# A change to a kernel

A Trainium2 kernel in raw Bass. Each change is traced through the code before it is run; then its result is given, and at the end why.

## The inputs

From the reference program:

~~~python
D_MODEL = 1024
BATCH = 1
SEQ = 256
DEPTH = 2
D_POOL = D_MODEL // 2
POOL_WINDOWS = (2, 4, 8, 16)
N_POOL_GROUPS = len(POOL_WINDOWS)
POOL_GROUP = D_POOL // N_POOL_GROUPS
D_ATTN = D_MODEL // 2
HEAD_DIM = 64
N_HEADS = D_ATTN // HEAD_DIM
DILATED_PATTERNS = ((128, 1), (512, 4), (2048, 16))
Q_BLOCK = 128
D_IN = D_POOL + 3 * D_ATTN
D_FF = 2816
N_EXPERTS = 8
TOP_K = 2
D_FF_EXPERT = 3584
EPS = 1e-6
N_DENSE = (DEPTH + 1) // 2
N_MOE = DEPTH // 2
D_MIX = D_MODEL
N_HEADS_A = 4
N_HEADS_B = 4
N_HEADS_C = D_MIX // HEAD_DIM - N_HEADS_A - N_HEADS_B
ROPE_DIM = HEAD_DIM // 4
ROPE_THETA = 500000.0
MOBA_BLOCK = 256
MOBA_TOPK = 3
DSA_TOPK = 256
IDX_HEADS = 8
IDX_DIM = 64
N_MOD = 9
RMS_EPS = 1e-6
NEG = -1e30
D_IN_2 = sum(SPLIT_SIZES)
_drawn_inputs = setup_inputs
def setup_inputs(seed=0):
    out = dict(first_inputs(seed))
    for name, value in second_inputs(seed + 1).items():
        if name != "x":
            out[name + "_2"] = value
    return out
def setup_inputs(seed=0):
    import zlib
    import numpy as np
    out = dict(_drawn_inputs(seed))
    spreads = {}
    factors = {'b_ada_2': 2.671, 'norm_g_2': 2.771, 'qk_g_2': 8.0, 'out_g_2': 4.263}
    for name, (base, spread) in spreads.items():
        noise = np.random.default_rng([zlib.crc32(name.encode()), seed]).standard_normal(out[name].shape)
        drawn = base * np.exp(spread * noise) if base else spread * noise
        out[name] = __import__('jax').numpy.asarray(drawn.astype(out[name].dtype))
    for name, factor in factors.items():
        out[name] = (out[name] * factor).astype(out[name].dtype)
    return out
~~~

## The kernel

This version passes the check below. Parts that the changes do not touch are left out, as marked.

~~~python
from contextlib import ExitStack
import concourse.bass as bass
import numpy as np
from concourse import mybir
P = 128
T = 256
D = 1024
KB = D // P
TT = T // P
D_FF = 2816
D_FFX = 3584
NE = 8
NS = 4
TILE = 3072
FB = TILE // KB // P
COLS = FB * P
HD = 64
N_MOD = 9
EPS = 1e-6
# ... lines 20 to 22 left out
MODB = N_MOD * KB
# ... lines 24 to 32 left out
ADA_PER = 2 * MODB // 4
ADA_SLOTS = 4
ADA_FFN = (0, 2, 3, 4)
MOD_BATCH = {5: 1, 6: 2, 7: 2, 8: 3, 9: 4, 10: 4}
STREAM = [IN1, OUTP, FF, IN1, OUTP, NE * FX] + [FF, IN2, OUTP, FF] * 2
STARTS = [sum(STREAM[:i]) for i in range(len(STREAM) + 1)]
N_TILES = STARTS[-1]
# ... lines 40 to 45 stand in the diff
CONST = {}
_at = 0
# ... lines 48 to 52 left out
    _at += _w
N_CONST = _at
# ... lines 55 to 64 stand in the diff
    ALU = mybir.AluOpType
    ACT = mybir.ActivationFunctionType
    AX = mybir.AxisListType.X
    ctx = ExitStack()
    with ctx:
        def sb(name, shape, dtype=fp32):
            return ctx.enter_context(nc.sbuf_tensor(name, shape, dtype))
        def sem(name):
            return ctx.enter_context(nc.semaphore(name))
        w_parts = sb("w_parts", [P, 2, 2, TILE], fp32r)
        w_hi, w_lo = w_parts[:, 0], w_parts[:, 1]
        ring = sb("ring", [P, NS, TILE])
        xT = sb("xT", [P, KB, T])
        hT = sb("hT", [P, KB, T])
        cat = hT
        a_hi = sb("a_hi", [P, KB, T], fp32r)
        a_lo = sb("a_lo", [P, KB, T], fp32r)
        sq = sb("sq", [P, KB, T])
        proj = sb("proj", [P, 21, T])
# ... lines 84 to 93 left out
        cat_sq = branch[:, 0:KB * T].rearrange("p (k t) -> p k t", k=KB)
# ... lines 95 to 98 left out
        norm_s = pT[:, 0:2, :, :].rearrange("p a k t -> p a (k t)")
# ... lines 100 to 115 left out
        wide = ctx.enter_context(nc.sbuf_tensor("wide", [P, 1], mybir.dt.int32))
        mod = sb("mod", [P, 2, MODB])
# ... lines 118 to 121 left out
        ones = sb("ones", [P, P])
        cst = sb("cst", [P, N_CONST])
        vec = sb("vec", [P, N_VEC])
# ... lines 125 to 129 left out
        def V(name, i=0, n=None):
            a, w = VEC[name]
            return vec[:, a + i:a + i + (n or 1)]
        ps = ctx.enter_context(nc.psum_tensor("ps", [P, 8, 512], fp32))
        Y = ps[:, 0:4, :].rearrange("p b (h t) -> p (b h) t", h=2)
        SS = ps[:, 6, :]
        tile_in = [sem(f"tile_in{s}") for s in range(NS)]
        tile_used = sem("tile_used")
        hi_ready = sem("hi_ready")
        split_ready = sem("split_ready")
        split_used = sem("split_used")
        ah_ready = sem("ah_ready")
        as_ready = sem("as_ready")
        ada_in = [sem(f"ada_in{s}") for s in range(ADA_SLOTS)]
# ... lines 144 to 146 left out
        loaded = sem("loaded")
        stored = sem("stored")
# ... lines 149 to 158 stand in the diff
        gu_ready = sem("gu_ready")
        sg_ready = sem("sg_ready")
        hid_ready = sem("hid_ready")
        in_ready = sem("in_ready")
        in_copied = sem("in_copied")
# ... lines 164 to 174 left out
        pt_copied = sem("pt_copied")
        o_ready = sem("o_ready")
# ... lines 177 to 183 stand in the diff
        route_exp_in = sem("route_exp_in")
        route_exp = sem("route_exp")
# ... lines 186 to 220 left out
        hid_top = sem("hid_top")
        mod_step = sem("mod_step")
# ... lines 223 to 229 stand in the diff
        root_ready = sem("root_ready")
        spread_ready = sem("spread_ready")
# ... lines 232 to 248 left out
        def after(engine, name, instruction):
            counts[name] += 1
            instruction.then_inc(chain[name], 1)
            engine.wait_ge(chain[name], counts[name])
# ... lines 253 to 257 left out
        UP = 2 * KB * P
# ... lines 259 to 264 left out
        UNITS_BEFORE = [0]
        for m in range(4):
            UNITS_BEFORE.append(UNITS_BEFORE[-1] + sum(in_units(m)))
        def up_part(c):
            return 2 * c - 1 if c else 0
# ... lines 270 to 283 left out
        def wait_unit(engine, m, u):
            i, last = unit_tile(m, u)
            if last:
# ... lines 287 to 292 stand in the diff
            for dst, src in ((vec[:, :], vectors), (xT[:, :, :], x_in), (cst[:, :], consts),
                             (wp[:, :, :], wpool), (wr[:, :, :], wrouter)):
                sp.dma_start(dst, src).then_inc(loaded, 16)
            def load(s, i):
                sp.dma_start(ring[:, s, :], wstream[i]).then_inc(tile_in[s], 16)
# ... lines 298 to 312 left out
        def _(pool):
            nc.gpsimd.memset(ones[:, :], 1.0).then_inc(const_set, 1)
# ... lines 315 to 317 left out
            pool.wait_ge(const_set, 4)
# ... lines 319 to 335 stand in the diff
                for i, step in enumerate((1, 2, 4, 8)):
                    dst = win[i % 2]
                    after(pool, "pool", nc.gpsimd.tensor_tensor(
                        dst[:, i:4, 16:16 + T], src[:, i:4, 16:16 + T],
                        src[:, i:4, 16 - step:16 - step + T], ALU.add))
                    after(pool, "pool", nc.gpsimd.tensor_scalar(
                        sq[:, i, 16:T], dst[:, i, 32:16 + T], 0.5 / step, None, ALU.mult))
                    after(pool, "pool", nc.gpsimd.tensor_tensor(
                        sq[:, i, 0:16], dst[:, i, 16:32], C("invcnt")[:, i * 16:(i + 1) * 16], ALU.mult))
                    src = dst
                nc.gpsimd.tensor_tensor(sq[:, 0:4, :], sq[:, 0:4, :], upad[:, :, 16:16 + T],
                                        ALU.subtract).then_inc(d_ready, 1)
            def softmax_units(m):
                for i in range(5):
                    if i < 4:
                        u, nk = 4 * m + i, P * (i % 2 + 1)
                        pool.wait_ge(max_ready, u + 1)
                        at = 16 * (u % 2)
                        nc.gpsimd.tensor_tensor(sm2[u % 2][:, :, 0:nk], sm2[u % 2][:, :, 0:nk],
                                                small[:, at:at + 4].unsqueeze(2).broadcast_to([P, 4, nk]),
                                                ALU.subtract).then_inc(sub_ready, 1)
                    if i > 0:
                        u, nk = 4 * m + i - 1, P * ((i - 1) % 2 + 1)
                        pool.wait_ge(rden_ready, u + 1)
                        at = 16 * (u % 2) + 8
                        nc.gpsimd.tensor_tensor(sm2[u % 2][:, :, 0:nk], sm2[u % 2][:, :, 0:nk],
                                                small[:, at:at + 4].unsqueeze(2).broadcast_to([P, 4, nk]),
                                                ALU.mult).then_inc(p_ready, 1)
            def ropes(m):
                n = len(PAIRS) * (m - 2)
                for i, (b, w) in enumerate(PAIRS):
                    pool.wait_ge(rot_ready, n + i + 1)
                    nc.gpsimd.tensor_tensor(proj[:, b:b + w, :], proj[:, b:b + w, :],
                                            C("cos").unsqueeze(1).broadcast_to([P, w, T]), ALU.mult)\
                        .then_inc(cos_ready, 1)
            def sticks(m):
                n = 8 * (m - 2)
                for h in range(9):
                    if h < 8:
                        pool.wait_ge(sp_ready, n + h + 1)
                        nc.gpsimd.tensor_tensor(st_d[:, h % 2, 2, :], st_d[:, h % 2, 0, :],
                                                C("strict"), ALU.mult).then_inc(spm_ready, 1)
                    if h > 0:
                        g = h - 1
# ... lines 380 to 421 stand in the diff
                            act.wait_ge(mod_done, MOD_BATCH[n])
                        shift = mod[:, (n - 5) // 3, 3 * ((n - 5) % 3) * KB + k:
# ... lines 424 to 429 stand in the diff
                    nc.scalar.activation(a_hi[:, k, :], src[:, k, :], ACT.Copy).then_inc(ah_ready, 1)
            def hi(stage, i, a, b):
                act.wait_ge(tile_in[(STARTS[stage] + i) % NS], 16 * ((STARTS[stage] + i) // NS + 1))
                q = SPLITS[stage] + i
                nc.scalar.activation(w_hi[:, q % 2, a:b], ring[:, (STARTS[stage] + i) % NS, a:b], ACT.Copy)\
                    .then_inc(hi_ready, 1)
            def hi_tile(stage, i):
                if i < STREAM[stage]:
                    q = SPLITS[stage] + i
                    if q >= 2:
                        act.wait_ge(split_used, q - 1)
                    for h in range(2):
                        hi(stage, i, h * TILE // 2, (h + 1) * TILE // 2)
# ... lines 443 to 445 left out
            def in_copies(m):
# ... lines 447 to 449 left out
                for b in range(feats):
                    wait_unit(act, m, b)
                    src = ps[:, u % 4, 0:T]
                    if m < 2 and b < 4:
                        dst, scale = upad[:, b, 16:16 + T], 1.0
                    else:
                        isq = (4 <= b < 8) if m < 2 else (13 <= b < 17)
                        dst, scale = proj[:, b, :], (HD ** -0.5 if isq else 1.0)
                    nc.scalar.activation(dst, src, ACT.Copy, scale=scale).then_inc(in_copied, 1)
                    u += 1
                    if b % FB == FB - 1:
# ... lines 461 to 470 stand in the diff
                    for tt in range(TT):
                        wait_unit(act, m, u - UNITS_BEFORE[m])
                        nc.scalar.activation(vtok[:, tt, at:at + w], ps[:, u % 4, 0:w], ACT.Copy)\
                            .then_inc(in_copied, 1)
# ... lines 475 to 479 left out
            def softmax_units(m, block0):
                for i in range(5):
# ... lines 482 to 486 left out
                    if i > 0:
# ... lines 488 to 497 left out
                        nc.scalar.activation(
                            cat[:, b:b + 2, tt * P:(tt + 1) * P],
                            ps[:, 4 + u % 2, 0:T].rearrange("p (b t) -> p b t", b=2), ACT.Copy)\
# ... lines 501 to 518 stand in the diff
            def mixer1(m):
# ... lines 520 to 527 left out
            def mixer2(m):
# ... lines 529 to 537 left out
                for h in range(9):
# ... lines 539 to 548 left out
                    if h > 0:
# ... lines 550 to 553 left out
                        nc.scalar.activation(st_d[:, g % 2, 3, :], st_d[:, g % 2, 1, :], ACT.Exp,
                                             scale=-1.0).then_inc(a_exp, 1)
                        if g % 2 and h >= 3:
# ... lines 557 to 574 stand in the diff
                def chunk(c, r=0, last=False):
# ... lines 576 to 610 left out
            def moe_first():
                act.wait_ge(split_used, SPLITS[MOE_STAGE])
                for n in range(2):
                    for half in range(2):
                        up_hi_half(n, 0, half)
                down_hi(0, 0)
# ... lines 617 to 671 left out
            def moe():
                act.wait_ge(wide_ready, 1)
                is_wide = nc.scalar.value_load(wide[0:1, 0:1], min_val=0, max_val=1)
                with nc.scalar.If(is_wide == 1):
# ... lines 676 to 688 stand in the diff
            for i in range(4):
                act.wait_ge(ht_ready, i + 1)
                nc.scalar.activation(htok[:, i // 2, (i % 2) * 512:(i % 2 + 1) * 512], ps[:, 4 + i % 2, :],
                                     ACT.Copy).then_inc(ht_copied, 1)
# ... lines 693 to 726 stand in the diff
                                                       ALU.mult, ALU.mult).then_inc(h_ready, 1)
                    elif n == 4:
                        nc.vector.scalar_tensor_tensor(xT[:, k, :], xT[:, k, :], V("final", k),
                                                       norm_s[:, 1, :], ALU.mult, ALU.mult)\
                            .then_inc(x_ready, 1)
                    else:
# ... lines 733 to 758 stand in the diff
                nc.vector.tensor_tensor(w_lo[:, q, a:b], ring[:, (STARTS[stage] + i) % NS, a:b],
                                        w_hi[:, q, a:b], ALU.subtract).then_inc(split_ready, 1)
                if free:
                    dve.wait_ge(split_ready, n + 1)
                    dve.sem_inc(tile_used, 1)
            def lo_tiles(stage, tiles):
# ... lines 765 to 776 stand in the diff
                        ins = nc.vector.scalar_tensor_tensor(xT[:, k, :], Y[:, k, :],
                                                             hg[:, gate, k:k + 1], xT[:, k, :],
                                                             ALU.mult, ALU.add)
                    ins.then_inc(x_ready, 1)
            def softmax_units(m, masks, mults, meanwhile=None):
                for i in range(5):
# ... lines 783 to 797 left out
                    if i > 0:
# ... lines 799 to 805 left out
                        after(dve, "dve", nc.vector.tensor_reduce(small[:, at + 4:at + 8], buf[:, :, 0:nk],
                                                                  AX, ALU.add))
                        nc.vector.reciprocal(small[:, at + 8:at + 12], small[:, at + 4:at + 8])\
# ... lines 809 to 820 stand in the diff
                    two = sq.rearrange("p (g k) t -> p g k t", g=2)
                    dve.wait_ge(csq_ready, m + 1)
                    after(dve, "dve", nc.vector.tensor_tensor(two[:, :, 0:2, :], two[:, :, 0:2, :],
# ... lines 824 to 835 stand in the diff
                    else:
                        g, root = V("out_g", (m - 2) * KB + k), Y[:, k, :]
# ... lines 838 to 844 stand in the diff
                lo(stage, j, h * TILE // 2, (h + 1) * TILE // 2, 2 * (SPLITS[stage] + j) + h, h == 1)
# ... lines 846 to 850 left out
            def mixer2(m):
# ... lines 852 to 858 stand in the diff
                    nc.vector.scalar_tensor_tensor(proj[:, b, :], proj[:, b, :],
# ... lines 860 to 990 left out
            def moe_first():
                for n in range(2):
                    for half in range(2):
                        up_lo_half(n, 0, half)
                down_lo(0, 0, xdown_first)
# ... lines 996 to 1046 left out
                def add(n_e, r, half, bank):
                    dve.wait_ge(ys_ready, r * 2 + (2 * n_e + half + 1))
                    x4 = xT[:, 4 * half:4 * half + 4, :]
                    dve.wait_ge(ys_added, r * 2 + (2 * n_e + half + 1))
                    nc.vector.tensor_tensor(x4, x4, ps[:, bank:bank + 2, :].rearrange("p b (h t) -> p (b h) t", h=2),
                                            ALU.add).then_inc(ys_added, 1)
# ... lines 1053 to 1139 left out
            def modulation(g):
# ... lines 1141 to 1144 left out
                for n in ((0,), (1, 2), (3,), (4, 5))[g]:
                    l, j = divmod(n, 3)
                    scale = mod[:, l, (3 * j + 1) * KB:(3 * j + 2) * KB]
                    nc.vector.scalar_tensor_tensor(gs[:, n, :], scale, 1.0, V("norm_g", n * KB, KB),
                                                   ALU.add, ALU.mult).then_inc(mod_step, 1)
                    nc.vector.tensor_scalar(hg[:, n, :], mod[:, l, (3 * j + 2) * KB:(3 * j + 3) * KB],
                                            1.0 if j == 1 else 0.5, None, ALU.mult).then_inc(mod_step, 1)
                if g == 0:
                    for i in range(0, 8):
                        nc.vector.tensor_scalar(qkg[:, i:i + 1], V("qk_g", i),
                                                HD ** -0.5 if i % 2 == 0 else 1.0, None, ALU.mult)\
# ... lines 1156 to 1186 stand in the diff
        def _(pe):
            mm = nc.tensor.matmul
            pe.wait_ge(loaded, 16 * 5)
            pe.wait_ge(const_set, 4)
            def mm3(o, stationary, moving, start, stop):
                mm(o, stationary[0], moving[0], start=start, stop=False, skip_group_check=True)
                mm(o, stationary[0], moving[1], start=False, stop=False, skip_group_check=True)
                return mm(o, stationary[1], moving[0], start=False, stop=stop, skip_group_check=True)
            def parts(stage, i, a, b):
                q = (SPLITS[stage] + i) % 2
                return w_hi[:, q, a:b], w_lo[:, q, a:b]
            def wait_half(stage, i, k):
                if k % (KB // 2) == 0:
                    pe.wait_ge(split_ready, 2 * (SPLITS[stage] + i) + k // (KB // 2) + 1)
# ... lines 1201 to 1226 stand in the diff
                        last = unit_tile(m, u - UNITS_BEFORE[m])[1]
                        ins.then_inc(split_used if last else in_ready, 1)
# ... lines 1229 to 1241 left out
            def outproj(m):
                stage = IN_STAGE[m] + 1
                for i in range(OUTP):
                    for b in range(min(FB, KB - i * FB)):
                        for k in range(KB):
                            if b == 0:
                                wait_half(stage, i, k)
                                if i == 0:
                                    wait_input(f"c{m}", k)
# ... lines 1251 to 1257 stand in the diff
                    pe.wait_ge(s_used, u)
                for h in range(4):
# ... lines 1260 to 1392 left out
            def ffn(f, n, norm_n):
# ... lines 1394 to 1409 stand in the diff
                    pe.wait_ge(split_ready, r * 2 + (2 * q0 + down_part(c, n) + 1))
                    for d in range(KB):
                        at = UP + d * P
# ... lines 1413 to 1418 stand in the diff
                for c in range(1, lead):
# ... lines 1420 to 1611 left out
def _proj_tiles(w):
    f = w.shape[1]
    n = -(-f // COLS)
    w = np.pad(w, ((0, 0), (0, n * COLS - f)))
# ... lines 1616 to 1626 stand in the diff
    return np.asarray(v).reshape(-1, P).T
# ... lines 1628 to 1630 left out
        at, w = CONST[name]
# ... lines 1632 to 1658 left out
    inv = np.float32(500000.0) ** (-np.arange(0, 16, 2, dtype=np.float32) / np.float32(16))
# ... lines 1660 to 1671 left out
def kernel(**inputs):
# ... lines 1673 to 1676 left out
    at = 0
    def add(tiles):
        nonlocal at
        stream[at:at + len(tiles)] = tiles
        at += len(tiles)
    for l in range(2):
        add(_proj_tiles(a["w_in"][l]))
        add(_proj_tiles(a["w_out"][l]))
        if l == 0:
# ... lines 1686 to 1692 stand in the diff
            w, np.cumsum([256, 256, 256, 256, 256, 256, 512, 64, 8, 512, 512]), axis=1)
# ... lines 1694 to 1701 left out
    cat_g = np.concatenate([np.concatenate([a["pool_scale"][l], a["attn_gain"][l]]) for l in range(2)])
# ... lines 1703 to 1709 stand in the diff
        "astream": astream,
# ... lines 1711 to 1725 left out
~~~

## The check

Each version is built for the chip and then run in the instruction-level simulator with its race detector on. The run must end, and the outputs must be finite and agree with the reference within bounds. A version can fail by a data race, a semaphore race, a deadlock, NaN or inf, wrong values, a read of memory that it has not written, or a refusal by the build. The simulator fills memory that was never written with NaN and refuses most reads of bytes that still belong to an earlier tile.

## Change 1, to the kernel above

~~~diff
--- before.py
+++ after.py
@@ -40,6 +40,8 @@
 IN_STAGE = (0, 3, 7, 11)
 FFN_STAGE = (2, 5, 6, 9, 10, 13)
 MOE_STAGE = 5
+HEADS = {0: 0, 1: 2, 2: 3, 5: 6, 6: 7, 7: 9, 8: 10, 9: 11, 10: 13}
+HEAD_AT = {n: i for i, n in enumerate(HEADS)}
 SPLITS = [STARTS[i] - (STREAM[MOE_STAGE] if i > MOE_STAGE else 0) for i in range(len(STREAM) + 1)]
 SPLIT_INPUTS = ["n0", "c0", "n1", "n2", "c1", "n5", "n6", "c2", "n7", "n8", "n9", "c3", "n10"]
 Y_STAGE = (1, 2, 4, 5, 6, 8, 9, 10, 12, 13)
@@ -55,10 +57,11 @@
 VEC = {}
 _at = 0
 for _n, _w in (("norm_mix", 2 * KB), ("norm_ffn", 2 * KB), ("final", KB), ("cat_g", 2 * KB),
-               ("norm_g", 6 * KB), ("out_g", 2 * KB), ("qk_g", 8), ("b_ada", 2 * MODB)):
+               ("norm_g", 6 * KB), ("out_g", 2 * KB), ("qk_g", 8), ("b_ada", 2 * MODB), ("eps", 1)):
     VEC[_n] = (_at, _w)
     _at += _w
 N_VEC = _at
+EPS_AT = VEC["eps"][0]
 def build(nc, x_in, wstream, astream, crow, wpool, wrouter, vectors, consts, out):
     fp32 = mybir.dt.float32
     fp32r = mybir.dt.float32r
@@ -149,10 +152,11 @@
         const_set = sem("const_set")
         x_ready = sem("x_ready")
         sq_ready = sem("sq_ready")
-        sqsum_ready = sem("sqsum_ready")
         csqsum_ready = sem("csqsum_ready")
         ss_ready = sem("ss_ready")
-        var_ready = sem("var_ready")
+        head_hi = sem("head_hi")
+        head_lo = sem("head_lo")
+        y_done = sem("y_done")
         std_ready = sem("std_ready")
         normed = sem("normed")
         h_ready = sem("h_ready")
@@ -177,7 +181,6 @@
         o_copied = sem("o_copied")
         csq_ready = sem("csq_ready")
         css_ready = sem("css_ready")
-        cvar_ready = sem("cvar_ready")
         cstd_ready = sem("cstd_ready")
         cat_ready = sem("cat_ready")
         logit_ready = sem("logit_ready")
@@ -223,7 +226,6 @@
         mod_done = sem("mod_done")
         qsq_ready = sem("qsq_ready")
         qss_ready = sem("qss_ready")
-        qvar_ready = sem("qvar_ready")
         qstd_ready = sem("qstd_ready")
         qk_ready = sem("qk_ready")
         rot_ready = sem("rot_ready")
@@ -287,6 +289,19 @@
                 engine.wait_ge(split_used, i + 1)
             else:
                 engine.wait_ge(in_ready, not_last[m, u])
+        def head_part(n, half):
+            wide = UP if HEADS[n] in FFN_STAGE else TILE
+            return slice(half * wide // 2, (half + 1) * wide // 2)
+        Y_COUNT = {}
+        done = 0
+        for stage in Y_STAGE:
+            if stage == MOE_STAGE:
+                continue
+            for k in range(KB):
+                last = k == KB - 1 or (stage not in FFN_STAGE and k % FB == FB - 1)
+                done += not last
+                Y_COUNT[stage, k] = (last, SPLITS[stage + 1] if stage in FFN_STAGE
+                                     else SPLITS[stage] + k // FB + 1) if last else (last, done)
         block = ctx.enter_context(nc.Block())
         @block.sync
         def _(sp):
@@ -319,17 +334,25 @@
             pool.wait_ge(loaded, 16 * 5)
             def row():
                 pool.dma_start(silu_row, crow).then_inc(crow_in, 16)
-            def ada_stream(g, more):
+            def ada_stream(g):
                 at = g * ADA_PER
                 for i in range(ADA_SLOTS):
                     if at:
                         pool.wait_ge(ada_used, at)
                     pool.dma_start(ada_w[:, i, :], astream[at + i]).then_inc(ada_in[i], 16)
-                with nc.gpsimd.Fori(1, more * ADA_PER // ADA_SLOTS) as r:
+                with nc.gpsimd.Fori(1, ADA_PER // ADA_SLOTS) as r:
                     for i in range(ADA_SLOTS):
                         pool.wait_ge(ada_used, r * ADA_SLOTS + (at + i - ADA_SLOTS + 1))
                         pool.dma_start(ada_w[:, i, :], astream[bass.ds(r * ADA_SLOTS + (at + i), 1), :, :]
                                        .rearrange("a p n -> p (a n)")).then_inc(ada_in[i], 16)
+            def head(n):
+                stage = HEADS[n]
+                s, q = STARTS[stage] % NS, SPLITS[stage] % 2
+                for half in range(2):
+                    at = head_part(n, half)
+                    pool.wait_ge(head_hi, 2 * HEAD_AT[n] + half + 1)
+                    nc.gpsimd.tensor_tensor(w_lo[:, q, at], ring[:, s, at], w_hi[:, q, at], ALU.subtract)\
+                        .then_inc(head_lo, 1)
             def windows(m):
                 pool.wait_ge(in_copied, UNITS_BEFORE[m] + 4)
                 src = upad
@@ -380,42 +403,61 @@
                         pool.wait_ge(a_exp, n + g + 1)
                         nc.gpsimd.tensor_tensor(st_d[:, g % 2, 3, :], st_d[:, g % 2, 3, :],
                                                 C("strict"), ALU.mult).then_inc(a_ready, 1)
-            for m in range(2):
-                windows(m)
-                softmax_units(m)
-                if m == 0:
-                    pool.wait_ge(as_ready, KB * (SPLIT_INPUTS.index("c0") + 1))
-                    row()
-                    ada_stream(0, 1)
+            head(0)
+            windows(0)
+            softmax_units(0)
+            head(1)
+            row()
+            ada_stream(0)
+            head(2)
+            windows(1)
+            softmax_units(1)
             pool.wait_ge(x_ready, KB * 4)
             row()
-            ada_stream(1, 1)
-            for m in range(2, 4):
-                ropes(m)
-                sticks(m)
-                softmax_units(m)
-                if m == 2:
-                    pool.wait_ge(as_ready, KB * (SPLIT_INPUTS.index("c2") + 1))
-                    row()
-                    ada_stream(2, 2)
+            head(5)
+            ada_stream(1)
+            head(6)
+            ropes(2)
+            sticks(2)
+            softmax_units(2)
+            head(7)
+            row()
+            ada_stream(2)
+            head(8)
+            ada_stream(3)
+            head(9)
+            ropes(3)
+            sticks(3)
+            softmax_units(3)
+            head(10)
         @block.scalar
         def _(act):
             act.wait_ge(loaded, 16 * 5)
             act.wait_ge(const_set, 4)
-            def norm(n, meanwhile=None):
-                for i in range(4):
+            def head(n, half):
+                stage, at = HEADS[n], head_part(n, half)
+                q = SPLITS[stage]
+                act.wait_ge(tile_in[STARTS[stage] % NS], 16 * (STARTS[stage] // NS + 1))
+                if q >= 2:
+                    act.wait_ge(split_used, q - 1)
+                nc.scalar.activation(w_hi[:, q % 2, at], ring[:, STARTS[stage] % NS, at], ACT.Copy)\
+                    .then_inc(head_hi, 1)
+            def norm(n):
+                if n in HEADS:
+                    head(n, 0)
+                for k in range(KB):
                     if n:
-                        act.wait_ge(x_ready, KB * (n - 1) + 2 * i + 2)
-                    nc.scalar.activation(sq[:, 2 * i:2 * i + 2, :], xT[:, 2 * i:2 * i + 2, :],
-                                         ACT.Square).then_inc(sq_ready, 1)
-                if meanwhile:
-                    meanwhile()
-                act.wait_ge(var_ready, n + 1)
-                nc.scalar.activation(norm_s[:, 0, :], norm_s[:, 0, :], ACT.Sqrt).then_inc(std_ready, 1)
-                if n < 5:
-                    if n < 3:
-                        split_input(f"n{n}", hT, h_ready, KB * n)
-                else:
+                        act.wait_ge(x_ready, KB * (n - 1) + k + 1)
+                    nc.scalar.activation(sq[:, k, :], xT[:, k, :], ACT.Square, scale=D ** -0.5)\
+                        .then_inc(sq_ready, 1)
+                act.wait_ge(ss_ready, n + 1)
+                nc.scalar.activation(norm_s[:, 0, :], SS[:, 0:T], ACT.Sqrt, bias=V("eps")).then_inc(std_ready, 1)
+                if n in HEADS:
+                    head(n, 1)
+                    act.sem_inc(hi_ready, 1 if HEADS[n] in FFN_STAGE else 2)
+                if n < 3:
+                    split_input(f"n{n}", hT, h_ready, KB * n)
+                elif n >= 5:
                     for k in range(KB):
                         act.wait_ge(normed, KB * (n - 5) + k + 1)
                         if k == 0:
@@ -424,6 +466,13 @@
                                     3 * ((n - 5) % 3) * KB + k + 1]
                         nc.scalar.activation(a_hi[:, k, :], sq[:, k, :], ACT.Identity, bias=shift)\
                             .then_inc(ah_ready, 1)
+                if n in HEADS:
+                    stage = HEADS[n]
+                    if stage in FFN_STAGE:
+                        act.wait_ge(split_used, SPLITS[stage])
+                        hi(stage, 1, 0, UP)
+                    else:
+                        hi_tile(stage, 1)
             def split_input(name, src, ready, before):
                 for k in range(KB):
                     act.wait_ge(ready, before + k + 1)
@@ -461,10 +510,11 @@
                         hi_tile(stage, b // FB + 2)
                     if m >= 2 and b == 8:
                         act.wait_ge(in_copied, UNITS_BEFORE[m] + 8)
-                        nc.scalar.activation(sq[:, :, :], proj[:, 0:8, :], ACT.Square).then_inc(qsq_ready, 1)
+                        nc.scalar.activation(sq[:, :, :], proj[:, 0:8, :], ACT.Square, scale=HD ** -0.5)\
+                            .then_inc(qsq_ready, 1)
                     if m >= 2 and b == 17:
-                        act.wait_ge(qvar_ready, m - 1)
-                        nc.scalar.activation(norm_s[0:16, 0, :], norm_s[0:16, 0, :], ACT.Sqrt)\
+                        act.wait_ge(qss_ready, m - 1)
+                        nc.scalar.activation(norm_s[0:16, 0, :], SS[0:16, 0:T], ACT.Sqrt, bias=vec[0:16, EPS_AT:EPS_AT + 1])\
                             .then_inc(qstd_ready, 1)
                 at = 0
                 for w in (IN1_V if m < 2 else IN2_V):
@@ -501,18 +551,19 @@
                             .then_inc(o_copied, 1)
                         if m >= 2 and tt == 1:
                             act.wait_ge(o_copied, u + 1)
-                            nc.scalar.activation(cat_sq[:, b:b + 2, :], cat[:, b:b + 2, :], ACT.Square)\
+                            nc.scalar.activation(cat_sq[:, b:b + 2, :], cat[:, b:b + 2, :], ACT.Square, scale=HD ** -0.5)\
                                 .then_inc(csq_ready, 1)
             def cat_norm(m):
                 if m < 2:
                     act.wait_ge(o_copied, 4 * (m + 1))
                     act.wait_ge(z_copied, 2 * (m + 1))
                     nc.scalar.activation(sq[:, :, :], cat[:, :, :], ACT.Square).then_inc(csq_ready, 1)
-                act.wait_ge(cvar_ready, m + 1)
+                act.wait_ge(css_ready, m + 1)
                 if m < 2:
-                    nc.scalar.activation(sq[:, 0:2, :], sq[:, 0:2, :], ACT.Sqrt).then_inc(cstd_ready, 1)
+                    nc.scalar.activation(sq[:, 0:2, :], SS.rearrange("p (b t) -> p b t", b=2), ACT.Sqrt,
+                                         scale=1.0 / 512, bias=V("eps")).then_inc(cstd_ready, 1)
                 else:
-                    nc.scalar.activation(norm_s[0:16, 0, :], norm_s[0:16, 0, :], ACT.Sqrt)\
+                    nc.scalar.activation(norm_s[0:16, 0, :], SS[0:16, 0:T], ACT.Sqrt, bias=vec[0:16, EPS_AT:EPS_AT + 1])\
                         .then_inc(cstd_ready, 1)
                 split_input(f"c{m}", cat, cat_ready, KB * m)
                 hi_outproj(IN_STAGE[m] + 1)
@@ -557,18 +608,14 @@
                             copy_sticks(m, (h - 1) // 2 - 1)
                 copy_sticks(m, 3)
                 act.wait_ge(co_copied, 4 * (m - 1))
-                nc.scalar.activation(cat_sq[:, 4:8, :], cat[:, 4:8, :], ACT.Square).then_inc(csq_ready, 1)
+                nc.scalar.activation(cat_sq[:, 4:8, :], cat[:, 4:8, :], ACT.Square, scale=HD ** -0.5)\
+                    .then_inc(csq_ready, 1)
                 softmax_units(m, 0)
                 cat_norm(m)
             def copy_sticks(m, pair):
                 act.wait_ge(co_ready, 8 * (m - 2) + 2 * pair + 2)
                 nc.scalar.activation(cat[:, 4 + pair, :], ps[:, 4 + pair % 2, 0:T], ACT.Copy)\
                     .then_inc(co_copied, 1)
-            def hi_first(f):
-                stage = FFN_STAGE[f]
-                for c in range(2):
-                    act.wait_ge(split_used, SPLITS[stage] + c - 1)
-                    hi(stage, c, 0, UP)
             def ffn(f, n):
                 base, stage = chunks_before(f), FFN_STAGE[f]
                 q0, i0 = SPLITS[stage], STARTS[stage]
@@ -676,13 +723,11 @@
                     moe_wide()
                 with nc.scalar.Else():
                     moe_fast()
-            def tiles_first(stage):
-                return lambda: [hi_tile(stage, i) for i in range(2)]
-            norm(0, tiles_first(0))
+            norm(0)
             mixer1(0)
-            norm(1, lambda: hi_first(0))
+            norm(1)
             ffn(0, FF)
-            norm(2, tiles_first(IN_STAGE[1]))
+            norm(2)
             mixer1(1)
             norm(3)
             moe_first()
@@ -693,34 +738,27 @@
             act.wait_ge(route_exp_in, 1)
             nc.scalar.activation(rt[:, 8, :, 0:1], rt[:, 7, :, 0:1], ACT.Exp).then_inc(route_exp, 1)
             moe()
-            norm(4, lambda: hi_first(2))
+            norm(4)
             for l in range(2):
-                norm(5 + 3 * l, (lambda: hi_first(4)) if l else None)
+                norm(5 + 3 * l)
                 ffn(2 + 2 * l, FF)
-                norm(6 + 3 * l, tiles_first(IN_STAGE[2 + l]))
+                norm(6 + 3 * l)
                 mixer2(2 + l)
-                norm(7 + 3 * l, lambda: hi_first(3 + 2 * l))
+                norm(7 + 3 * l)
                 ffn(3 + 2 * l, FF)
         @block.vector
         def _(dve):
             dve.wait_ge(loaded, 16 * 5)
             dve.wait_ge(const_set, 4)
-            def mean_eps(dst, src, inv, signal):
-                nc.vector.tensor_scalar(dst, src, inv, EPS, ALU.mult, ALU.add).then_inc(signal, 1)
-            def norm(n, meanwhile=None, later=None):
-                for i in range(1, 4):
-                    dve.wait_ge(sq_ready, 4 * n + i + 1)
-                    after(dve, "dve", nc.vector.tensor_tensor(sq[:, 0:2, :], sq[:, 0:2, :],
-                                                              sq[:, 2 * i:2 * i + 2, :], ALU.add))
-                nc.vector.tensor_tensor(sq[:, 0, :], sq[:, 0, :], sq[:, 1, :], ALU.add)\
-                    .then_inc(sqsum_ready, 1)
-                if meanwhile:
-                    meanwhile()
-                dve.wait_ge(ss_ready, n + 1)
-                mean_eps(norm_s[:, 0, :], SS[:, 0:T], 1.0 / D, var_ready)
+            def norm(n):
+                if n >= 5:
+                    s_at = lambda k: 3 * ((n - 5) % 3) * KB + k
+                    e = SPLIT_INPUTS.index(f"n{n}")
+                elif n < 3:
+                    e = SPLIT_INPUTS.index(f"n{n}")
                 dve.wait_ge(std_ready, n + 1)
                 after(dve, "dve", nc.vector.reciprocal(norm_s[:, 1, :], norm_s[:, 0, :]))
-                for k in range(KB):
+                def scaled(k):
                     if n < 4:
                         g = V("norm_ffn" if n % 2 else "norm_mix", (n // 2) * KB + k)
                         nc.vector.scalar_tensor_tensor(hT[:, k, :], xT[:, k, :], g, norm_s[:, 1, :],
@@ -733,26 +771,44 @@
                         nc.vector.scalar_tensor_tensor(sq[:, k, :], xT[:, k, :],
                                                        gs[:, n - 5, k:k + 1], norm_s[:, 1, :],
                                                        ALU.mult, ALU.mult).then_inc(normed, 1)
-                if n not in (3, 4):
-                    split_input(f"n{n}", hT if n < 3 else sq)
-                if later:
-                    later()
-            def split_input(name, src):
-                e = SPLIT_INPUTS.index(name)
-                n = int(name[1:])
+                def rest(k):
+                    dve.wait_ge(ah_ready, KB * e + k + 1)
+                    if n >= 5:
+                        dve.wait_ge(normed, KB * (n - 5) + k + 1)
+                        at = s_at(k)
+                        nc.vector.scalar_tensor_tensor(
+                            a_lo[:, k, :], sq[:, k, :], mod[:, (n - 5) // 3, at:at + 1], a_hi[:, k, :],
+                            ALU.add, ALU.subtract).then_inc(as_ready, 1)
+                    else:
+                        dve.wait_ge(h_ready, KB * n + k + 1)
+                        nc.vector.tensor_tensor(a_lo[:, k, :], hT[:, k, :], a_hi[:, k, :],
+                                                ALU.subtract).then_inc(as_ready, 1)
+                if n in (3, 4):
+                    for k in range(KB):
+                        scaled(k)
+                else:
+                    scaled(0)
+                    for k in range(1, KB):
+                        scaled(k)
+                        rest(k - 1)
+                    rest(KB - 1)
+                if n in HEADS:
+                    stage = HEADS[n]
+                    dve.wait_ge(head_lo, 2 * HEAD_AT[n] + 2)
+                    if stage in FFN_STAGE:
+                        dve.sem_inc(split_ready, 1)
+                        lo(stage, 1, 0, UP, 2 * SPLITS[stage] + 1, False)
+                    else:
+                        dve.sem_inc(split_ready, 2)
+                        dve.sem_inc(tile_used, 1)
+                        lo_tiles(stage, [1])
+            def split_cat(m):
+                e = SPLIT_INPUTS.index(f"c{m}")
                 for k in range(KB):
                     dve.wait_ge(ah_ready, KB * e + k + 1)
-                    if name[0] == "n" and n >= 5:
-                        dve.wait_ge(normed, KB * (n - 5) + k + 1)
-                        at = 3 * ((n - 5) % 3) * KB + k
-                        ins = nc.vector.scalar_tensor_tensor(
-                            a_lo[:, k, :], src[:, k, :], mod[:, (n - 5) // 3, at:at + 1], a_hi[:, k, :],
-                            ALU.add, ALU.subtract)
-                    else:
-                        dve.wait_ge(h_ready if name[0] == "n" else cat_ready, KB * n + k + 1)
-                        ins = nc.vector.tensor_tensor(a_lo[:, k, :], src[:, k, :], a_hi[:, k, :],
-                                                      ALU.subtract)
-                    ins.then_inc(as_ready, 1)
+                    dve.wait_ge(cat_ready, KB * m + k + 1)
+                    nc.vector.tensor_tensor(a_lo[:, k, :], cat[:, k, :], a_hi[:, k, :],
+                                            ALU.subtract).then_inc(as_ready, 1)
             def lo(stage, i, a, b, n, free):
                 dve.wait_ge(hi_ready, n + 1)
                 q = (SPLITS[stage] + i) % 2
@@ -765,12 +821,10 @@
                 for i in tiles:
                     for h in range(2):
                         lo(stage, i, h * TILE // 2, (h + 1) * TILE // 2, 2 * (SPLITS[stage] + i) + h, h == 1)
-            def lo_first(f, c):
-                stage = FFN_STAGE[f]
-                lo(stage, c, 0, UP, 2 * SPLITS[stage] + up_part(c), False)
             def residual(r, gate=None):
-                dve.wait_ge(split_used, SPLITS[Y_STAGE[r] + 1])
                 for k in range(KB):
+                    last, count = Y_COUNT[Y_STAGE[r], k]
+                    dve.wait_ge(split_used if last else y_done, count)
                     if gate is None:
                         ins = nc.vector.tensor_tensor(xT[:, k, :], xT[:, k, :], Y[:, k, :], ALU.add)
                     else:
@@ -809,12 +863,8 @@
                             .then_inc(rden_ready, 1)
                         if meanwhile and i < 4:
                             meanwhile(i)
-            def head_roots(sums_ready, n, var_ready_, std_ready_, meanwhile=None):
-                dve.wait_ge(sums_ready, n)
-                mean_eps(norm_s[0:16, 0, :], SS[0:16, 0:T], 1.0 / HD, var_ready_)
-                if meanwhile:
-                    meanwhile()
-                dve.wait_ge(std_ready_, n)
+            def head_roots(rooted, n):
+                dve.wait_ge(rooted, n)
                 nc.vector.reciprocal(norm_s[0:16, 1, :], norm_s[0:16, 0, :]).then_inc(root_ready, 1)
             def cat_norm(m):
                 if m < 2:
@@ -824,12 +874,10 @@
                                                               two[:, :, 2:4, :], ALU.add))
                     nc.vector.tensor_tensor(two[:, :, 0, :], two[:, :, 0, :], two[:, :, 1, :], ALU.add)\
                         .then_inc(csqsum_ready, 1)
-                    dve.wait_ge(css_ready, m + 1)
-                    mean_eps(sq[:, 0:2, :], SS.rearrange("p (b t) -> p b t", b=2), 1.0 / 512, cvar_ready)
                     dve.wait_ge(cstd_ready, m + 1)
                     after(dve, "dve", nc.vector.reciprocal(sq[:, 0:2, :], sq[:, 0:2, :]))
                 else:
-                    head_roots(css_ready, m + 1, cvar_ready, cstd_ready)
+                    head_roots(cstd_ready, m + 1)
                 for k in range(KB):
                     if m < 2:
                         g, root = V("cat_g", m * KB + k), sq[:, k // 4, :]
@@ -838,7 +886,7 @@
                         dve.wait_ge(spread_ready, KB // 2 * (2 * (m - 2) + 1) + k // 2 + 1)
                     nc.vector.scalar_tensor_tensor(cat[:, k, :], cat[:, k, :], g, root,
                                                    ALU.mult, ALU.mult).then_inc(cat_ready, 1)
-                split_input(f"c{m}", cat)
+                split_cat(m)
                 lo_tiles(IN_STAGE[m] + 1, range(2, OUTP))
             def lo_outproj(m, j, h):
                 stage = IN_STAGE[m] + 1
@@ -852,7 +900,8 @@
                 l = m - 2
                 tiles = STREAM[IN_STAGE[m]]
                 lo_tiles(IN_STAGE[m], range(2, 7))
-                head_roots(qss_ready, l + 1, qvar_ready, qstd_ready, lambda: lo_tiles(IN_STAGE[m], [7]))
+                lo_tiles(IN_STAGE[m], [7])
+                head_roots(qstd_ready, l + 1)
                 lo_tiles(IN_STAGE[m], range(8, tiles))
                 for b in range(8):
                     dve.wait_ge(spread_ready, KB * l + b // 2 + 1)
@@ -1156,31 +1205,28 @@
                             .then_inc(mod_step, 1)
                 dve.wait_ge(mod_step, 8 + 2 * (1, 3, 4, 6)[g])
                 dve.sem_inc(mod_done, 1)
-            def tiles_first(stage):
-                return [lambda i=i: lo_tiles(stage, [i]) for i in range(2)]
-            def chunks_first(f):
-                return [lambda c=c: lo_first(f, c) for c in range(2)]
-            norm(0, *tiles_first(0))
+            norm(0)
             mixer1(0)
             residual(0)
-            norm(1, *chunks_first(0))
+            norm(1)
             ffn(0, FF)
             residual(1)
-            norm(2, *tiles_first(IN_STAGE[1]))
+            norm(2)
             mixer1(1)
             residual(2)
-            norm(3, later=moe_first)
+            norm(3)
+            moe_first()
             router()
             moe()
-            norm(4, *chunks_first(2))
+            norm(4)
             for l in range(2):
-                norm(5 + 3 * l, *(chunks_first(4) if l else ()))
+                norm(5 + 3 * l)
                 ffn(2 + 2 * l, FF)
                 residual(4 + 3 * l, 3 * l)
-                norm(6 + 3 * l, *tiles_first(IN_STAGE[2 + l]))
+                norm(6 + 3 * l)
                 mixer2(2 + l)
                 residual(5 + 3 * l, 3 * l + 1)
-                norm(7 + 3 * l, *chunks_first(3 + 2 * l))
+                norm(7 + 3 * l)
                 ffn(3 + 2 * l, FF)
                 residual(6 + 3 * l, 3 * l + 2)
         @block.tensor
@@ -1201,26 +1247,41 @@
             def wait_input(name, k):
                 pe.wait_ge(as_ready, KB * SPLIT_INPUTS.index(name) + k + 1)
             def norm(n):
-                pe.wait_ge(sqsum_ready, n + 1)
-                mm(SS[:, 0:T], ones[:, :], sq[:, 0, :], start=True, stop=True).then_inc(ss_ready, 1)
+                for k in range(KB):
+                    pe.wait_ge(sq_ready, KB * n + k + 1)
+                    ins = mm(SS[:, 0:T], ones[:, :], sq[:, k, :], start=k == 0, stop=k == KB - 1)
+                ins.then_inc(ss_ready, 1)
+            def wait_head(n, k):
+                if k % (KB // 2) == 0:
+                    pe.wait_ge(head_lo, 2 * HEAD_AT[n] + k // (KB // 2) + 1)
+                wait_input(f"n{n}", k)
             def wait_h(n, k):
                 pe.wait_ge(h_ready, KB * n + k + 1)
             def inproj(m, n):
                 u = UNITS_BEFORE[m]
                 stage = IN_STAGE[m]
                 feats = IN1_F if m < 2 else IN2_F
-                for i in range(feats):
+                for b in range(FB):
+                    if u + b >= 4:
+                        pe.wait_ge(in_copied, u + b - 3)
+                for k in range(KB):
+                    wait_head(n, k)
+                    for b in range(FB):
+                        at = k * COLS + b * P
+                        ins = mm3(ps[:, (u + b) % 4, 0:T], parts(stage, 0, at, at + P),
+                                  (a_hi[:, k, :], a_lo[:, k, :]), k == 0, k == KB - 1)
+                        if k == KB - 1:
+                            ins.then_inc(split_used if b == FB - 1 else in_ready, 1)
+                u += FB
+                for i in range(1, feats):
                     if m >= 2 and i == 5:
                         pe.wait_ge(qsq_ready, m - 1)
                         head_sums(qss_ready, sq, range(KB))
                     for b in range(FB):
-                        if u >= 4:
-                            pe.wait_ge(in_copied, u - 3)
+                        pe.wait_ge(in_copied, max(u - 3, 1))
                         for k in range(KB):
                             if b == 0:
                                 wait_half(stage, i, k)
-                                if i == 0:
-                                    wait_input(f"n{n}", k)
                             at = k * COLS + b * P
                             ins = mm3(ps[:, u % 4, 0:T], parts(stage, i, at, at + P),
                                       (a_hi[:, k, :], a_lo[:, k, :]), k == 0, k == KB - 1)
@@ -1251,7 +1312,7 @@
                             at = k * COLS + b * P
                             ins = mm3(Y[:, i * FB + b, :], parts(stage, i, at, at + P),
                                       (a_hi[:, k, :], a_lo[:, k, :]), k == 0, k == KB - 1)
-                    ins.then_inc(split_used, 1)
+                        ins.then_inc(split_used if Y_COUNT[stage, i * FB + b][0] else y_done, 1)
             def scores(u, tt, qb, kb):
                 nk = P * (tt + 1)
                 if u:
@@ -1394,16 +1455,17 @@
                 base, stage = chunks_before(f), FFN_STAGE[f]
                 q0 = SPLITS[stage]
                 def up(c, r=0):
-                    pe.wait_ge(split_ready, r * 2 + (2 * q0 + up_part(c) + 1))
+                    if c:
+                        pe.wait_ge(split_ready, r * 2 + (2 * q0 + up_part(c) + 1))
                     if base + c >= 2:
                         pe.wait_ge(hid_ready, r + (base + c - 1))
-                    for g in range(2):
-                        for k in range(KB):
-                            if c == 0 and g == 0:
-                                wait_input(f"n{norm_n}", k)
-                            at = (g * KB + k) * P
-                            ins = mm3(ps[:, 4 + c % 2, g * T:(g + 1) * T], parts(stage, c, at, at + P),
-                                      (a_hi[:, k, :], a_lo[:, k, :]), k == 0, k == KB - 1)
+                    for k, g in [(k, g) for k in range(KB) for g in range(2)] if c == 0 else \
+                            [(k, g) for g in range(2) for k in range(KB)]:
+                        if c == 0 and g == 0:
+                            wait_head(norm_n, k)
+                        at = (2 * k + g) * P
+                        ins = mm3(ps[:, 4 + c % 2, g * T:(g + 1) * T], parts(stage, c, at, at + P),
+                                  (a_hi[:, k, :], a_lo[:, k, :]), k == 0 and (c > 0 or g == 0), k == KB - 1)
                     ins.then_inc(gu_ready, 1)
                 def down(c, r=0):
                     pe.wait_ge(hid_ready, r + (base + c + 1))
@@ -1413,6 +1475,8 @@
                         ins = mm3(Y[:, d, :], parts(stage, c, at, at + P),
                                   (hid_hi[:, c % 2, :], hid_lo[:, c % 2, :]),
                                   c == 0 and d % 2 == 0, c == n - 1)
+                        if c == n - 1 and d < KB - 1:
+                            ins.then_inc(y_done, 1)
                     ins.then_inc(split_used, 1)
                 lead, rounds = ffn_loop(n)
                 up(0)
@@ -1616,11 +1680,6 @@
     return w.reshape(KB, P, n, COLS).transpose(2, 1, 0, 3).reshape(n, P, TILE)
 def _ffn_tiles(wg, wu, wd):
     n = wg.shape[1] // P
-    g = wg.reshape(KB, P, n, P).transpose(2, 1, 0, 3).reshape(n, P, D)
-    u = wu.reshape(KB, P, n, P).transpose(2, 1, 0, 3).reshape(n, P, D)
-    return np.concatenate([g, u, wd.reshape(n, P, D)], axis=2)
-def _moe_tiles(wg, wu, wd):
-    n = wg.shape[1] // P
     gu = np.stack([w.reshape(KB, P, n, P).transpose(2, 1, 0, 3) for w in (wg, wu)], axis=3)
     return np.concatenate([gu.reshape(n, P, 2 * D), wd.reshape(n, P, D)], axis=2)
 def _col(v):
@@ -1686,7 +1745,7 @@
             add(_ffn_tiles(a["ffn_wg"][0], a["ffn_wu"][0], a["ffn_wd"][0]))
         else:
             for e in range(NE):
-                add(_moe_tiles(a["moe_wg"][0, e], a["moe_wu"][0, e], a["moe_wd"][0, e]))
+                add(_ffn_tiles(a["moe_wg"][0, e], a["moe_wu"][0, e], a["moe_wd"][0, e]))
     for l in range(2):
         w = a["w_in_2"][l]
         qa, ka, va, qb, kb, vb, qi, ki, wi, qc, kc, vc = np.split(
@@ -1703,7 +1762,7 @@
     qk = np.concatenate([np.tile(a["qk_g_2"], (1, 1, 2)).reshape(-1)])
     vectors = np.concatenate([_col(v) for v in (
         a["norm_mix"], a["norm_ffn"], a["final_norm"], cat_g, a["norm_g_2"], a["out_g_2"], qk,
-        a["b_ada_2"])], axis=1)
+        a["b_ada_2"], np.full(P, EPS, np.float32))], axis=1)
     host = {
         "x_in": a["x"][0].T.reshape(KB, P, T).transpose(1, 0, 2),
         "wstream": stream,
~~~

### Trace

1. Hunks in order.
- `HEADS`, `HEAD_AT`: nine norms whose first weight tile is split early.
- `VEC` gains `eps`; `EPS_AT`.
- Semaphores: `sqsum_ready`, `var_ready`, `cvar_ready`, `qvar_ready` removed; `head_hi`, `head_lo`, `y_done` added.
- `head_part`, `Y_COUNT`.
- Pool: `ada_stream(g)` in four groups; `head(n)` writes `w_lo` (fp32r); new order.
- Act: `head` writes `w_hi`; eight squares per norm; `Sqrt` reads `SS` (bank 6) with bias; `sem_inc(hi_ready)`; `hi_first` removed.
- Act q-norm and cat-norm: `Sqrt` straight from `SS`.
- DVE: `norm` interleaves `scaled`/`rest`; `sem_inc` on `split_ready`, `tile_used`; `residual` waits per block; `mean_eps` removed.
- PE: eight-matmul `norm`; tile 0 of `inproj` k-outer on three banks; `y_done` in `outproj` and `down`; `up` reads `(2k+g)*P`.
- Host: `_ffn_tiles` interleaved; eps column.

2. Operands. `V("eps")` is column `EPS_AT`; the host appends `np.full(P, EPS)`, which `_col` turns into one column, last, as in `VEC`. It arrives with `vec` under `loaded` ≥ 80. Act reads PSUM, Pool touches only SBUF. Whether GpSimd may write an fp32r output: the Trainium skill does not say. Scales: (x·D^-0.5)² summed gives the mean; `HD ** -0.5` likewise; the m<2 cat norm keeps plain squares with `scale=1/512`. Consistent. Layout: `gu` is [n, P, k, g, P], so offset (2k+g)·P matches `up`, and half 0 (0:1024 of `UP`=2048) holds k 0..3, matching `wait_head`.

3. Counts. `sq_ready` now 8 per norm; PE waits `KB*n+k+1`: 1..8 for n=0. `hi_ready` for a non-FFN head: +2 by `sem_inc`, +2 by `hi_tile(stage,1)`, the old 4. FFN: +1, then `hi(stage,1,0,UP)` +1; DVE waits `2*SPLITS+1+1`, the old `up_part(1)=1` value. For n=5 the old DVE passed no `chunks_first`, yet act's `norm(4)` ran `hi_first(2)`; where the matching DVE splits sat is left out. The printed lists hold no such call after the change, so no double count shows.

4. `sem_inc(hi_ready, 2)` on act follows `head(n,1)` with no wait. The Trainium skill's "PSUM — Partial Sum Buffer" warns that a sequencer increment fires before earlier engine work completes. Does anything read tile 0 on those counts? DVE no longer splits the part of tile 0 that `head` copies; Pool waits on `head_hi`, attached to the activation. Can early increments satisfy an older wait? Before the `sem_inc`, act waited `split_used ≥ q-1` in `head` and `x_ready`; the previous stage's `lo` waits are already past. Its `x_ready` wait puts it after DVE's residual. No ambiguity found.

5. DVE `sem_inc(split_ready)` follows `dve.wait_ge(head_lo, 2*HEAD_AT+2)`, so both halves are complete, and `tile_used` frees the ring slot after Pool's read, which followed act's read. PE tile 0 waits `head_lo`; tile 1 waits `split_ready ≥ 2*(SPLITS+1)+1`: 3 for stage 0 = 2 + first `lo`. Closed.

6. `w_hi[q%2]` reuse in `head`: wait `split_used ≥ q-1` means tile q-2 is consumed. For n=1 (stage 2, outproj with 3 tiles before): q-2 is outproj tile 1, same slot. Pool's `w_lo` write inherits that via `head_hi`. FFN tile 1 waits `split_used ≥ SPLITS[stage]`, equal to the old c=1 wait. For n=5, `SPLITS[6] = SPLITS[5]`; MoE uses `w_parts` under semaphores of its own. Act's `head(5,0)` follows `norm(4)`, whose squares wait `x_ready` from the MoE end, and `ss_ready` from PE after its MoE matmuls. Ordered.

7. `sq` reads and writes. PE reads `sq[:,k]` for eight matmuls; DVE `scaled` (n≥5) overwrites `sq` after `std_ready`, which follows `ss_ready` on the last matmul; "TensorE: Matmul & The Clock Gate" states matmuls complete in program order. `SS` rewritten at the next norm only after residual, after DVE's `std_ready` wait. In the m<2 cat norm act writes `sq[:,0:2]` after `css_ready`. Fine. For norm(4) to norm(5): act squares 5 overwrite `sq[:,k]` after act's own wait on `ss_ready` 5. Fine; PE's norm 5 writes bank 6 after `sq_ready`, from squares waiting `x_ready` of DVE's `scaled` after `std_ready`. Closed.

8. Bank 6 in mixer2: act reads `SS[0:16]` at b==17 after `qss_ready`; a later PE write to bank 6 is in lines left out.

9. `up(0)` interleaved groups in bank 4: `start` only at k=0, g=0. g=0's first matmul clears the bank's bits and sets columns 0:256; g=1's first matmul finds bits clear on 256:512 and overwrites; later ones add. Disjoint columns, the documented idiom. Inproj tile 0 uses three different banks `(u+b)%4`, each started once.

10. `Y_COUNT`, stage 1 (outproj): k=0,1 → `y_done` 1,2; k=2 last → `split_used` SPLITS+1; k=3,4 → 3,4; k=5 last; k=6 → 5; k=7 last, SPLITS+7//3+1 = +3. PE increments match these. FFN: d=0..6 → `y_done`, d=7 → `split_used ≥ SPLITS[stage+1]`. Counts agree, provided `c == n-1` is traced once outside the loop.

11. What does the per-block wait allow? `Y = ps[:, 0:4, :]` with `h=2`: `Y[:,k]` lies in bank k//2, columns (k%2)·256. Outproj m=0: PE finishes `Y[:,0]` (24 matmuls), increments `y_done` to 1, and goes straight to `Y[:,1]`, bank 0, all 128 partitions. DVE `residual(0)` at k=0 waits `y_done ≥ 1` only, then `tensor_tensor(xT[:,0], xT[:,0], Y[:,0])` reads bank 0. PE's b=1 matmuls carry no wait (`wait_half`, `wait_input` only at b==0), and nothing makes them wait for DVE or DVE wait for them. The old wait `split_used ≥ SPLITS[Y_STAGE[r]+1]` covered all of `Y`.

12. Could DVE's preceding work order it anyway? Before `residual(0)` DVE runs `lo_tiles(stage, range(2, OUTP))`, tile 2, waiting `hi_ready`; act's copy of tile 2 presumably needs `split_used ≥ q-1`, tile 0 consumed, so k=0,1,2 are complete. That may close k=0. At k=2 (bank 1) DVE reads while PE writes `Y[:,3]`, bank 1, in tile 1: DVE has waited only for tile 0, and tile 1 was split earlier. Unordered. At k=4 the read follows `y_done` 4 while PE writes `Y[:,5]` in bank 2; at k=6, `y_done` 5 with `Y[:,7]` in bank 3. In FFN `down` the last chunk repeats this for d=0,2,4,6. The page cited in step 4 states that a TensorE write and a VectorE read on one bank and quadrant collide even at disjoint columns. In `outproj`, `start=True` on `Y[:,k+1]` also touches the bank's bits, though data stays intact.

13. Pool order: `head(1)` replaces the `as_ready` wait before `row()`; `head_hi` for n=1 half 1 follows `std_ready`, later than c0. `head(5)` precedes `ada_stream(1)`, and act's `head(5,·)` needs its `tile_in` and `split_used` waits and the norm 4 and 5 sums; `mod_done` is waited after `head(5,1)`. No cycle in printed lines.

14. Weighing. Counts, layouts and accumulation flags close. The residual's read of `Y[:,k]` for even k is unordered with PE's write to `Y[:,k+1]` in the same bank, on every schedule, first in `residual(0)`. A build refusal of Pool's fp32r write rests on nothing printed. The forecast is a PSUM bank conflict, reported as a data race.

Verdict before the run: it fails with a data race (chance of passing: 12 in 100).

### Result

The version failed with a data race.

~~~text
PsumBankConflict: PSUM bank conflict (core 0): DVE READ(ps) and the earlier PE WRITE(ps) both use PSUM bank 1, partitions 0-31, and nothing orders them: the earlier instruction is PE instruction #558 and engine DVE is only synchronized with PE instructions through #534.
Prior Instruction I-9313 :  PE Matmult out=[dt.float32@ps_set+768:[[4096, 128], [1, 256]]] in=[dt.float32r@a_hi_set+1792:[[2048, 128], [1, 256]], dt.float32r@w_parts_set+11904:[[12288, 128], [1, 128]]] start_tensor_calc=False stop_tensor_calc=True tile_size=(128, 128) tile_position=(0, 0)  update:S[y_done]++1
Current Instruction I-4248 : DVE TensorTensor wait:S[split_used]>=7 out=[dt.float32@xT_set+512:[[2048, 128], [1, 256]]] in=[dt.float32@xT_set+512:[[2048, 128], [1, 256]], dt.float32@ps_set+512:[[4096, 128], [1, 256]]] op=AluOpType.add  update:S[x_ready]++1
~~~

## Trying a fix

Step 12 found it. DVE reads `ps+512`, `Y[:,2]`, after `split_used` ≥ 7, while PE #558 writes `ps+768`, `Y[:,3]`, in bank 1, with DVE synchronized only through #534. Each residual read must wait for its bank's odd block, in FFN stages too.

~~~diff
--- before.py
+++ after.py
@@ -824,5 +824,5 @@
             def residual(r, gate=None):
                 for k in range(KB):
-                    last, count = Y_COUNT[Y_STAGE[r], k]
+                    last, count = Y_COUNT[Y_STAGE[r], k | 1]
                     dve.wait_ge(split_used if last else y_done, count)
                     if gate is None:
~~~

`k | 1` names the last block written in the bank of `Y[:,k]`. Output projections then wait for `y_done` +2 and +3, then `split_used` +2 and +3; FFN stages wait for blocks 1, 3, 5 and 7. PE finishes in order, so the bank is quiet, and no new increment or cycle arises. The risk is a second fault hidden behind `residual(0)`: the reordered Pool streams, the early `Sqrt` writes, or `y_done` inside a left-out FFN loop. Chance of passing: 72 in 100.

The patched version passed the check.

The run confirms that waiting for the bank's odd block removes the conflict and that the forecast's worry about a left-out FFN loop did not come true in the simulator; the patched version was not run on a chip. This cures the fault without extra order. It gives up only the overlap of an even block's read with its bank partner's matmuls. Waits between banks stay split, and the one line serves output projections and FFN stages.

## Why change 1 failed

The rule comes from the Trainium skill's "PSUM — Partial Sum Buffer": two engines must be kept apart per bank and quadrant, not per address. Before the change, `residual` waited once for `split_used ≥ SPLITS[Y_STAGE[r] + 1]`, the end of the whole stage, so PE had left all four banks of `Y`.

On a chip, by that page, overlapping accesses raise a collision error and the read mostly returns wrong data (not run).

The trace in hindsight. Steps 11 and 12 decided it: step 12 named the reported pair. Step 3 is false in one sentence: it says the place of the DVE splits matching act's old `hi_first(2)` is left out, but the diff prints them as the removed line `norm(4, *chunks_first(2))`; this did not touch the verdict. Steps 11 and 14 overstate in calling the k=0 read unordered, which the run does not show. The result is consistent with step 12's guess that tile 2's split orders k=0, since the first report is bank 1, not bank 0; that guess rested on `hi_outproj`, which is left out. The build accepted Pool's fp32r write to `w_lo` (step 2), and the patched version keeps it. Steps 6, 8 and 10 leaned on left-out lines, which the patched version leaves unchanged. The conflicts that step 12 named for k=4, k=6 and FFN `down` were never reported on their own; `k | 1` covers them too, and no run tested them apart.

To carry over. When one wait for a whole PSUM result is replaced by per-block waits, map each block to its bank. Order each read against every TensorE write to that bank in the partition quadrants it reads, not only against the writes of its own block: the reader waits for the write, as here, or the write waits for the reader.
